# A change to a kernel

A Trainium2 kernel in Tile. Each change is traced through the code before it is run; then its result is given, and at the end why.

## The reference

~~~python
import math
import jax, jax.numpy as jnp
from jax import lax
import numpy as np
D_MODEL = 1024
BATCH = 1
SEQ = 1024
DEPTH = 2
N_A_LAYERS = DEPTH // 2
N_B_LAYERS = DEPTH - N_A_LAYERS
GLA_HEADS = 4
GLA_DK = D_MODEL // 2
GLA_DV = D_MODEL
GLA_HK = GLA_DK // GLA_HEADS
GLA_HV = GLA_DV // GLA_HEADS
GLA_GATE_RANK = 16
GLA_GATE_NORM = 16.0
GLA_CHUNK = 64
DIFF_HEADS = 8
DIFF_HD = D_MODEL // (2 * DIFF_HEADS)
DIFF_VD = 2 * DIFF_HD
DIFF_QK = DIFF_HEADS * 2 * DIFF_HD
DIFF_V = DIFF_HEADS * DIFF_VD
Q_BLOCK = 128
ROPE_THETA = 10000.0
D_FF = 2816
CONV_WIDTH = 3
EPS = 1e-6
kernel_name = 'yoco_gla_diffattn_convffn'
def rmsnorm(x, w):
    xf = x.astype(jnp.float32)
    y = xf * lax.rsqrt(jnp.mean(xf * xf, axis=-1, keepdims=True) + EPS)
    return (y * w.astype(jnp.float32)).astype(x.dtype)
def rope_tables(seq):
    pos = jnp.arange(seq, dtype=jnp.float32)
    inv = ROPE_THETA ** (-jnp.arange(0, DIFF_HD, 2, dtype=jnp.float32) / DIFF_HD)
    f = pos[:, None] * inv[None, :]
    emb = jnp.concatenate([f, f], axis=-1)
    return jnp.cos(emb), jnp.sin(emb)
def apply_rope(x, cos, sin):
    c = cos[None, :, None, None, :]
    s = sin[None, :, None, None, :]
    x1, x2 = jnp.split(x, 2, axis=-1)
    rot = jnp.concatenate([-x2, x1], axis=-1)
    return (x.astype(jnp.float32) * c + rot.astype(jnp.float32) * s).astype(x.dtype)
def gla_mix(h, w_qkvg, w_gk1, w_gk2, b_gk, onorm_w, w_o):
    B, S, _ = h.shape
    C = GLA_CHUNK
    N = S // C
    proj = h @ w_qkvg
    q, k, v, g = jnp.split(proj, [GLA_DK, 2 * GLA_DK, 2 * GLA_DK + GLA_DV], axis=-1)
    gk = jax.nn.log_sigmoid(((h @ w_gk1) @ w_gk2 + b_gk).astype(jnp.float32)) / GLA_GATE_NORM
    def heads_k(t):
        return t.astype(jnp.float32).reshape(B, N, C, GLA_HEADS, GLA_HK).transpose(0, 3, 1, 2, 4)
    q = heads_k(q) * (GLA_HK ** -0.5)
    k = heads_k(k)
    gk = heads_k(gk)
    v = v.astype(jnp.float32).reshape(B, N, C, GLA_HEADS, GLA_HV).transpose(0, 3, 1, 2, 4)
    b = jnp.cumsum(gk, axis=3)
    b_last = b[:, :, :, -1:, :]
    q_in = q * jnp.exp(b)
    k_in = k * jnp.exp(-b)
    k_end = k * jnp.exp(b_last - b)
    causal = jnp.tril(jnp.ones((C, C), dtype=bool))
    scores = jnp.einsum('bhncd,bhnjd->bhncj', q_in, k_in)
    scores = jnp.where(causal, scores, 0.0)
    o_intra = jnp.einsum('bhncj,bhnje->bhnce', scores, v)
    contrib = jnp.einsum('bhncd,bhnce->bhnde', k_end, v)
    decay = jnp.exp(b_last[:, :, :, 0, :])
    def step(state, inp):
        d, c = inp
        return d[..., None] * state + c, state
    init = jnp.zeros((B, GLA_HEADS, GLA_HK, GLA_HV), jnp.float32)
    _, s_prev = lax.scan(step, init, (jnp.moveaxis(decay, 2, 0), jnp.moveaxis(contrib, 2, 0)))
    s_prev = jnp.moveaxis(s_prev, 0, 2)
    o_inter = jnp.einsum('bhncd,bhnde->bhnce', q_in, s_prev)
    o = (o_intra + o_inter).transpose(0, 2, 3, 1, 4).reshape(B, S, GLA_HEADS, GLA_HV)
    o = rmsnorm(o.astype(h.dtype), onorm_w).reshape(B, S, GLA_DV)
    o = o * jax.nn.silu(g)
    return o @ w_o
def shared_kv(h, kv_norm_w, w_kv, cos, sin):
    B, S, _ = h.shape
    kv = rmsnorm(h, kv_norm_w) @ w_kv
    k, v = jnp.split(kv, [DIFF_QK], axis=-1)
    k = apply_rope(k.reshape(B, S, DIFF_HEADS, 2, DIFF_HD), cos, sin)
    v = v.reshape(B, S, DIFF_HEADS, DIFF_VD)
    return k, v
def diff_attn(h, k_sh, v_sh, w_q, lam_p, subln_w, w_o, lam_init, cos, sin):
    B, S, _ = h.shape
    q = apply_rope((h @ w_q).reshape(B, S, DIFF_HEADS, 2, DIFF_HD), cos, sin)
    lp = lam_p.astype(jnp.float32)
    lam = jnp.exp(jnp.sum(lp[0] * lp[1])) - jnp.exp(jnp.sum(lp[2] * lp[3])) + lam_init
    nqb = S // Q_BLOCK
    qb = jnp.moveaxis(q.reshape(B, nqb, Q_BLOCK, DIFF_HEADS, 2, DIFF_HD), 1, 0)
    kpos = jnp.arange(S)
    scale = DIFF_HD ** -0.5
    def block(args):
        qblk, i = args
        s = jnp.einsum('bqhcd,bkhcd->bhcqk', qblk, k_sh).astype(jnp.float32) * scale
        qpos = i * Q_BLOCK + jnp.arange(Q_BLOCK)
        mask = kpos[None, :] <= qpos[:, None]
        s = jnp.where(mask[None, None, None], s, -jnp.inf)
        p = jax.nn.softmax(s, axis=-1)
        a = p[:, :, 0] - lam * p[:, :, 1]
        return jnp.einsum('bhqk,bkhe->bqhe', a.astype(v_sh.dtype), v_sh)
    o = lax.map(block, (qb, jnp.arange(nqb)))
    o = jnp.moveaxis(o, 0, 1).reshape(B, S, DIFF_HEADS, DIFF_VD)
    o = rmsnorm(o, subln_w) * (1.0 - lam_init)
    return o.reshape(B, S, DIFF_V) @ w_o
def conv_ffn(h, w_in, conv_w, conv_b, w_out):
    S = h.shape[1]
    u = h @ w_in
    up = jnp.pad(u, ((0, 0), (CONV_WIDTH - 1, 0), (0, 0)))
    c = sum(up[:, j:j + S, :] * conv_w[j] for j in range(CONV_WIDTH)) + conv_b
    a, g = jnp.split(c, 2, axis=-1)
    return (jax.nn.silu(g) * a) @ w_out
def setup_inputs(seed: int = 0) -> dict:
    key = jax.random.key(seed)
    ks = jax.random.split(key, 24)
    def nrm(k, shape, scale):
        return jax.random.normal(k, shape, jnp.float32) * scale
    def gain(k, shape):
        return 1.0 + 0.02 * jax.random.normal(k, shape, jnp.float32)
    D = D_MODEL
    return {
        'x': nrm(ks[0], (BATCH, SEQ, D), 1.0),
        'attn_norm_w': gain(ks[1], (DEPTH, D)),
        'ffn_norm_w': gain(ks[2], (DEPTH, D)),
        'gla_w_qkvg': nrm(ks[3], (N_A_LAYERS, D, 2 * GLA_DK + 2 * GLA_DV), D ** -0.5),
        'gla_w_gk1': nrm(ks[4], (N_A_LAYERS, D, GLA_GATE_RANK), D ** -0.5),
        'gla_w_gk2': nrm(ks[5], (N_A_LAYERS, GLA_GATE_RANK, GLA_DK), GLA_GATE_RANK ** -0.5),
        'gla_b_gk': nrm(ks[6], (N_A_LAYERS, GLA_DK), 0.1),
        'gla_onorm_w': gain(ks[7], (N_A_LAYERS, GLA_HV)),
        'gla_w_o': nrm(ks[8], (N_A_LAYERS, GLA_DV, D), GLA_DV ** -0.5),
        'kv_norm_w': gain(ks[9], (D,)),
        'w_kv': nrm(ks[10], (D, DIFF_QK + DIFF_V), D ** -0.5),
        'diff_w_q': nrm(ks[11], (N_B_LAYERS, D, DIFF_QK), D ** -0.5),
        'diff_lambda': nrm(ks[12], (N_B_LAYERS, 4, DIFF_HD), 0.1),
        'diff_subln_w': gain(ks[13], (N_B_LAYERS, DIFF_VD)),
        'diff_w_o': nrm(ks[14], (N_B_LAYERS, DIFF_V, D), DIFF_V ** -0.5),
        'ffn_w_in': nrm(ks[15], (DEPTH, D, 2 * D_FF), D ** -0.5),
        'ffn_conv_w': nrm(ks[16], (DEPTH, CONV_WIDTH, 2 * D_FF), CONV_WIDTH ** -0.5),
        'ffn_conv_b': nrm(ks[17], (DEPTH, 2 * D_FF), 0.02),
        'ffn_w_out': nrm(ks[18], (DEPTH, D_FF, D), D_FF ** -0.5),
        'final_norm_w': gain(ks[19], (D,)),
    }
def reference(x, attn_norm_w, ffn_norm_w, gla_w_qkvg, gla_w_gk1, gla_w_gk2, gla_b_gk, gla_onorm_w, gla_w_o,
              kv_norm_w, w_kv, diff_w_q, diff_lambda, diff_subln_w, diff_w_o,
              ffn_w_in, ffn_conv_w, ffn_conv_b, ffn_w_out, final_norm_w):
    S = x.shape[1]
    cos, sin = rope_tables(S)
    h = x
    k_sh = None
    v_sh = None
    for l in range(DEPTH):
        if l == N_A_LAYERS:
            k_sh, v_sh = shared_kv(h, kv_norm_w, w_kv, cos, sin)
        a_in = rmsnorm(h, attn_norm_w[l])
        if l < N_A_LAYERS:
            h = h + gla_mix(a_in, gla_w_qkvg[l], gla_w_gk1[l], gla_w_gk2[l], gla_b_gk[l], gla_onorm_w[l], gla_w_o[l])
        else:
            j = l - N_A_LAYERS
            lam_init = 0.8 - 0.6 * math.exp(-0.3 * l)
            h = h + diff_attn(a_in, k_sh, v_sh, diff_w_q[j], diff_lambda[j], diff_subln_w[j], diff_w_o[j], lam_init, cos, sin)
        h = h + conv_ffn(rmsnorm(h, ffn_norm_w[l]), ffn_w_in[l], ffn_conv_w[l], ffn_conv_b[l], ffn_w_out[l])
    return rmsnorm(h, final_norm_w)
_drawn_inputs = setup_inputs
def setup_inputs(seed=0):
    import zlib
    import numpy as np
    out = dict(_drawn_inputs(seed))
    spreads = {}
    factors = {'ffn_norm_w': 2.716,
     'gla_onorm_w': 3.798,
     'kv_norm_w': 3.954,
     'diff_subln_w': 5.78,
     'final_norm_w': 2.83}
    for name, (base, spread) in spreads.items():
        noise = np.random.default_rng([zlib.crc32(name.encode()), seed]).standard_normal(out[name].shape)
        drawn = base * np.exp(spread * noise) if base else spread * noise
        out[name] = __import__('jax').numpy.asarray(drawn.astype(out[name].dtype))
    for name, factor in factors.items():
        out[name] = (out[name] * factor).astype(out[name].dtype)
    return out
~~~

## The kernel

This version passes the check below. Parts that the changes do not touch are left out, as marked.

~~~python
import math
from collections import deque
from contextlib import ExitStack
import concourse.bass as bass
import concourse.tile as tile
from concourse import mybir
from concourse._compat import with_exitstack
F32 = mybir.dt.float32
F32R = mybir.dt.float32r
BF16 = mybir.dt.bfloat16
AF = mybir.ActivationFunctionType
ALU = mybir.AluOpType
AX = mybir.AxisListType
P = 128
S = 1024
D = 1024
ND = D // P
NB = S // P
HALF = 512
# ... lines 20 to 25 stand in the diff
DORD = (0, 4, 1, 5, 2, 6, 3, 7)
T256 = 7
WIN = 4
LASTF = 4
EX = 2
SK = 1
PF = (4, 4)
CV = (2, 3, 4, 5)
# ... lines 34 to 39 left out
def trunk(
    ctx: ExitStack,
    tc: tile.TileContext,
    xT: bass.AP,
    gains: bass.AP,
    gk1: bass.AP,
    gk2: bass.AP,
    bgk: bass.AP,
    onorm: bass.AP,
    w_gla: bass.AP,
    w_go: bass.AP,
    w_in: bass.AP,
    conv: bass.AP,
    w_out: bass.AP,
    w_v: bass.AP,
    w_k: bass.AP,
    w_q: bass.AP,
    lam_p: bass.AP,
    subln: bass.AP,
    w_do: bass.AP,
    cos_t: bass.AP,
    sin_t: bass.AP,
    ident_t: bass.AP,
    maskb_t: bass.AP,
    out: bass.AP,
):
    nc = tc.nc
    PE, ACT, DVE, POOL = nc.tensor, nc.scalar, nc.vector, nc.gpsimd
# ... lines 68 to 74 stand in the diff
        count[0] += 1
        return f"{s}_{count[0]}"
    def U(name, dt=F32):
        return up.tile([P, 1026], dt, tag="u", name=uid(name))[:, 0:1024]
    def rawtile(name):
# ... lines 80 to 85 stand in the diff
        eng.tensor_tensor(out=o, in0=a, in1=b, op=op)
    def stt(eng, o, a, s, b, op0, op1):
        eng.scalar_tensor_tensor(out=o, in0=a, scalar=s, in1=b, op0=op0, op1=op1)
    def lo_of(eng, lo, x, hi, scale=1.0):
        stt(eng, lo, x, scale, hi.bitcast(F32), ALU.mult, ALU.subtract)
    ctx.enter_context(tc.manual_schedule(engines={PE.engine, ACT.engine, nc.sync.engine}))
    ACT.preload_act_table_set("natural_log_exp_and_others")
    gains_sb = const.tile([P, 6, ND], F32, name="gains_sb")
# ... lines 94 to 103 left out
    for hd in range(GH):
# ... lines 105 to 118 left out
    for hh in range(AH):
        plan.append((w_k[hh], (G_KV, 0, 8)))
        plan.append((w_q[hh], (G_ATTN1, 0, 8)))
# ... lines 122 to 124 left out
    loaded, ready = deque(), deque()
    nxt, pair, held = [0], [], [False]
    LOADS, AHEAD, WENG = 3, 2, DVE
    def emit_load():
# ... lines 129 to 131 left out
        for src in srcs:
            raws.append(rawtile("raw"))
            nc.sync.dma_start(raws[-1], src)
        loaded.append((raws, g))
    def emit_split(eng=None):
        eng = eng or WENG
# ... lines 138 to 142 left out
        raws, g = loaded.popleft()
# ... lines 144 to 147 left out
        raw, = raws
        hi = U("wh", F32R)
        lo = U("wl", F32R)
        if g is not None:
            gi, k0, nk = g
            rv = raw.rearrange("p (k n) -> p k n", k=nk)
            gb = gains_sb[:, gi, k0:k0 + nk].unsqueeze(2).broadcast_to([P, nk, 1024 // nk])
            tt(eng, rv, rv, gb, ALU.mult)
        ACT.activation(hi, raw, AF.Copy)
        if eng is POOL:
            tt(POOL, lo, raw, hi.bitcast(F32), ALU.subtract)
        else:
            lo_of(DVE, lo, raw, hi)
        ready.append((hi, lo))
    def halves(x, name, eng=None):
        t = U(name, F32R)
        ACT.activation(t[:, H(0)], x, AF.Copy)
        if eng is POOL:
            tt(POOL, t[:, H(1)], x, t[:, H(0)].bitcast(F32), ALU.subtract)
        else:
            lo_of(DVE, t[:, H(1)], x, t[:, H(0)])
        return t
    def sums(ra, rg):
        tmp = U("wt")
        a11, a12, a21, a22 = ra[:, H(0)], ra[:, H(1)], rg[:, H(0)], rg[:, H(1)]
        s1, s2 = tmp[:, H(0)], tmp[:, H(1)]
# ... lines 174 to 177 left out
    def pieces(ra, rg):
        a11, a12, s3, a22, s1, s2 = sums(ra, rg)
# ... lines 180 to 194 left out
        for a11, a12, s3, a22, s1, s2 in xs:
# ... lines 196 to 204 left out
    def prefetch(n, eng=None):
# ... lines 206 to 215 left out
    def proj_half(w, X, hf, ps=None, ks=range(ND)):
# ... lines 217 to 228 left out
    def rsqrt_begin(ssq_ps, n, width, eps=None):
        m = sm.tile([P, NB], F32, tag="rs_m", name=uid("rs_m"))[:, 0:width]
        y0 = sm.tile([P, NB], F32, tag="rs_y", name=uid("rs_y"))[:, 0:width]
        if eps is None:
            DVE.tensor_scalar(out=m, in0=ssq_ps, scalar1=1.0 / n, scalar2=EPS, op0=ALU.mult, op1=ALU.add)
        else:
            stt(DVE, m, ssq_ps, 1.0 / n, eps, ALU.mult, ALU.add)
        tt(POOL, y0, m, nhalf[:, 0:width], ALU.pow)
        return m, y0
    def rsqrt_end(y, width, m, y0):
        t = sm.tile([P, NB], F32, tag="rs_t", name=uid("rs_t"))[:, 0:width]
        tt(DVE, t, m, y0, ALU.mult)
        tt(DVE, t, t, y0, ALU.mult)
        DVE.tensor_scalar(out=t, in0=t, scalar1=-0.5, scalar2=1.5, op0=ALU.mult, op1=ALU.add)
        tt(DVE, y, y0, t, ALU.mult)
    def bcast_rows(col8, sl):
        ps = PS("rb")
        for i, b in enumerate(range(sl.start // P, sl.stop // P)):
            PE.matmul(ps[:, i * P:(i + 1) * P], col8[:, b:b + 1].broadcast_to([P, P]), ident, start=True, stop=True)
        return ps
    def split(x, scale=1.0, eng=DVE):
        xh = U("xh", F32R)
        xl = U("xl", F32R)
        ACT.activation(xh, x, AF.Copy, scale=scale)
        if eng is POOL:
            tt(POOL, xl, x, xh.bitcast(F32), ALU.subtract)
        else:
            lo_of(DVE, xl, x, xh, scale)
        return xh, xl
    class Norm:
        pool_adds = ND - 1
        def __init__(self, g=None, want_split=True):
            self.X, self.n, self.g, self.want = [], 0, g, want_split
        def add(self, x):
            d = self.n
            self.n += 1
            if self.want:
                self.X.append(split(x, scale=1.0 if self.g is None else gain(self.g, d)))
            if d == 0:
                self.acc = U("ssq")
                tt(POOL, self.acc, x, x, ALU.mult)
# ... lines 270 to 273 left out
        def finish1(self):
            st = PS("st")
            for b in range(NB):
                PE.matmul(st[:, b:b + 1], self.acc[:, b * P:(b + 1) * P], ones[:, 0:1], start=True, stop=True)
            self.rtok = sm.tile([P, NB], F32, tag="rtok", name=uid("rtok"), bufs=2)
            rsqrt_small(self.rtok, st[:, 0:NB], D, NB)
# ... lines 280 to 283 left out
    class Wide:
        def __init__(self, g, hs):
            self.g, self.hs, self.x = g, hs, {}
            self.acc = U("ssq")
            self.rtok = sm.tile([P, NB], F32, tag="rtok", name=uid("rtok"), bufs=2)
            self.f = {q: [] for q in ("11", "21", "22", "t1", "t2", "t3", "t4")}
        def add(self, d, hf, x):
# ... lines 291 to 295 left out
            else:
                sq = U("sq")[:, 0:HALF]
                ACT.activation(sq, b, AF.Square)
                tt(DVE, a, a, sq, ALU.add)
        def begin(self, hf):
            st = PS("st")
            for b in range(4 * hf, 4 * hf + 4):
                PE.matmul(st[:, b:b + 1], self.acc[:, b * P:(b + 1) * P], ones[:, 0:1], start=True, stop=True)
            self.rs = rsqrt_begin(st[:, 4 * hf:4 * hf + 4], D, 4)
        def end(self, hf):
            rsqrt_end(self.rtok[:, 4 * hf:4 * hf + 4], 4, *self.rs)
            self.ps = bcast_rows(self.rtok, H(hf))
        def scaled(self, d, hf):
            x = self.x[d][:, H(hf)]
            stt(DVE, x, x, gain(self.g, d), self.ps, ALU.mult, ALU.mult)
            return x
        def factor0(self, d):
            self.f["11" if d < ND // 2 else "21"].append(halves(self.scaled(d, 0), "xp"))
        def factors1(self):
            f, n = self.f, ND // 2
            a1, a2 = ([self.x[q * n + d][:, H(0)] for d in range(n)] for q in range(2))
            b2 = [self.scaled(n + d, 1) for d in range(n)]
            for d in range(n):
                f["22"].append(halves(b2[d], "xp"))
# ... lines 320 to 332 stand in the diff
            self.x.clear()
    class Late:
        def __init__(self, g, hs):
            self.g, self.hs, self.X, self.begun, self.ps = g, hs, [None] * ND, set(), {}
            self.acc = U("ssq")
            self.rtok = sm.tile([P, NB], F32, tag="rtok", name=uid("rtok"), bufs=2)
            self.rbc = U("rbc")
        def add(self, d, sl, x):
# ... lines 341 to 350 left out
            if self.X[d] is None:
                self.X[d] = (U("xh", F32R), U("xl", F32R)) if self.g is None else U("hg")
            t = self.X[d]
            if self.g is None:
                ACT.activation(t[0][:, sl], x, AF.Copy)
                lo_of(DVE, t[1][:, sl], x, t[0][:, sl])
            else:
                ACT.activation(t[:, sl], x, AF.Copy, scale=gain(self.g, d))
# ... lines 359 to 361 left out
        def begin(self, sl):
            st = PS("st")
            b0, b1 = sl.start // P, sl.stop // P
            for b in range(b0, b1):
                PE.matmul(st[:, b:b + 1], self.acc[:, b * P:(b + 1) * P], ones[:, 0:1], start=True, stop=True)
            self.rs = rsqrt_begin(st[:, b0:b1], D, b1 - b0)
        def end(self, sl):
            b0, b1 = sl.start // P, sl.stop // P
            rsqrt_end(self.rtok[:, b0:b1], b1 - b0, *self.rs)
        def spread(self, sl):
# ... lines 372 to 375 left out
            ACT.activation(self.rbc[:, sl], ps, AF.Copy)
            for q in range(0, sl.stop - sl.start, 256):
                self.ps[sl.start + q] = ps[:, q:q + 256]
        def finish2(self, sl):
            self.spread(sl)
            if self.g is not None:
                for q in range(sl.start, sl.stop, 256):
                    self.write(slice(q, q + 256), range(ND), (2, 5))
        def write(self, sl, ds, pool):
            for d in ds:
# ... lines 386 to 388 left out
                if d in pool:
                    tt(POOL, o, self.X[d][:, sl], self.rbc[:, sl], ALU.mult)
                else:
                    tt(DVE, o, self.X[d][:, sl], self.ps[sl.start], ALU.mult)
                if d % 2 == 1:
                    nc.sync.dma_start(out.rearrange("d p t -> p d t")[:, d - 1:d + 1, sl], self.o)
    hs = [[dram.tile([P, S], F32, name=f"hs{l}_{d}") for d in range(ND)] for l in range(2)]
    td = [[dram.tile([P, 7, 2, HALF], F32, name=f"td{l}_{j}") for j in range((NF // 2 + 1) // 2)] for l in range(2)]
    nm = Norm(G_ATTN0)
    X = nm.X
    tps, qps = [PS("pf"), PS("pf")], [PS("pf"), PS("pf")]
    AHEAD, LOADS = 0, 0
    for d in range(ND):
# ... lines 402 to 406 left out
        for hf in range(2):
            if d == 0:
                proj_half(ws, X, hf, tps[hf], [d])
                continue
            for j, x in enumerate(X[d]):
                PE.matmul(tps[hf], wg[:, d], x[:, H(hf)], start=False, stop=(d == ND - 1 and j == 1))
# ... lines 413 to 439 left out
    class Decay:
        def __init__(self, hd):
            self.hd = hd
        def gate(self):
            bias = bgk_sb[:, self.hd:self.hd + 1]
# ... lines 445 to 528 left out
            sg = sm.tile([P, GV], F32, tag="t256", name=uid("sg"), bufs=T256)
# ... lines 530 to 563 left out
                s = sm.tile([P, GV], F32, tag="t256", name=uid("state"), bufs=T256)
# ... lines 565 to 571 left out
            junk = sm.tile([P, GV], F32, tag="t256", name=uid("junk"), bufs=T256)
# ... lines 573 to 599 left out
    def gate_rank():
# ... lines 601 to 603 left out
        ACT.activation(T, tf, AF.Copy)
# ... lines 605 to 612 left out
    for hd in range(GH):
# ... lines 614 to 632 left out
    def og_load(k):
        t = rawtile("ogr")
        nc.sync.dma_start(t, od[k // 2][:, k % 2])
        O.append(split(t))
    for k in range(OGP):
        after(GH - 1, 12 - OGP + k, og_load, k)
    def run_side(u):
        for f, a in side.pop(u, ()):
            f(*a)
    for hd in range(GH):
        begin(hd)
        for u in range(12):
            if u < 2:
                hds[hd].q(u)
            elif u < 4:
# ... lines 648 to 651 left out
    del X
    nf = Wide(G_FFN0, hs[0])
    wos = [take() for _ in range(4)]
    pss = [PS("wo") for _ in range(4)]
# ... lines 656 to 662 left out
    for e in range(2):
        oh, ol = U("oh", F32R), U("ol", F32R)
        for j in range(2):
            src = prev.og[j][:, H(e)]
            ACT.activation(oh[:, H(j)], src, AF.Copy)
            lo_of(DVE, ol[:, H(j)], src, oh[:, H(j)])
        O.append((oh, ol))
    hx = []
    for hf in range(2):
        for d in range(ND):
# ... lines 673 to 675 left out
                if d >= 4:
                    wos.append(take())
            elif d == ND - 1:
                prefetch(PF[0])
            t = hx[d]
            ps = proj_half(wos[d], O, hf, *((pss[d], range(ND - 2, ND)) if hf == 0 and d < 4 else ()))
            tt(DVE, t[:, H(hf)], ps, t[:, H(hf)], ALU.add)
# ... lines 683 to 695 stand in the diff
    def ffn(l, nm, g):
        nonlocal AHEAD
        nonlocal LOADS
        F = nm.f
        FS = ("11", "t2", "21", "t3", "t1", "t4", "22")
        up_tiles = {}
        def mid(i, n, o):
            ua, ug = up_tiles[i]
            a1, a2, g1, g2 = (t[:, 2 + q * HALF:2 + (q + 1) * HALF] for t in (ua, ug) for q in range(2))
            if i < 2:
                if n == 0:
                    ACT.activation(g1, o, AF.Copy)
                elif n == 2:
                    tt(DVE, a1, o, g1, ALU.add)
                elif n == 6:
                    ACT.activation(a2, o, AF.Copy)
                elif n == 4:
                    ACT.activation(g2, o, AF.Copy)
                    tt(DVE, a2, o, a2, ALU.add)
                elif n == 1:
                    tt(DVE, g1, o, g1, ALU.add)
                    tt(POOL, a2, a2, g1, ALU.add)
                elif n == 3:
# ... lines 719 to 723 left out
            if n == 0:
                ACT.activation(a1, o, AF.Copy)
            elif n == 1:
                tt(DVE, a2, o, a1, ALU.add)
            elif n == 2:
                tt(DVE, a1, o, a1, ALU.add)
            elif n == 3:
                tt(DVE, g1, o, a2, ALU.add)
            elif n == 4:
                tt(DVE, g2, o, g1, ALU.add)
                tt(DVE, a2, o, a2, ALU.add)
            elif n == 5:
# ... lines 736 to 738 left out
        def product(i, n):
            if n == 0:
                ut = [up.tile([P, 1026], F32, tag="u", name=uid("u")) for _ in range(2)]
# ... lines 742 to 745 left out
            o = PS("pf")
            fs = F[FS[n]]
            for k in range(ND // 2):
                wh, wl = w[:, k * P:(k + 1) * P], w[:, HALF + k * P:HALF + (k + 1) * P]
                xh, xl = fs[k][:, H(0)], fs[k][:, H(1)]
                PE.matmul(o, wh, xh, start=(k == 0), stop=False)
                PE.matmul(o, wl, xh, start=False, stop=False)
                PE.matmul(o, wh, xl, start=False, stop=(k == ND // 2 - 1))
            return o
        def conv_0(f, ut):
            c = U("c")
            ACT.activation(c, ut[:, 2:2 + S], AF.Identity, scale=cv[:, l, f, 2:3], bias=cv[:, l, f, 3:4])
            return c
        def conv_1(f, ut, c):
            stt(DVE, c, ut[:, 1:1 + S], cv[:, l, f, 1:2], c, ALU.mult, ALU.add)
            stt(DVE, c, ut[:, 0:S], cv[:, l, f, 0:1], c, ALU.mult, ALU.add)
# ... lines 762 to 766 left out
        def conv_g0(i):
            cg[i] = conv_0(NF + i, up_tiles[i][1])
            conv_1(NF + i, up_tiles.pop(i)[1], cg[i])
        def conv_g1(i):
            gt = cg.pop(i)
            ACT.activation(gt, gt, AF.Silu)
            a = ca.pop(i)
            tt(DVE, a, a, gt, ALU.mult)
# ... lines 775 to 907 left out
        for g_, (n, j) in enumerate(steps):
# ... lines 909 to 948 left out
            if l == 1 and n == 6 and j == NJ - LASTF - 1:
                for d in range(4):
                    x = ht[d][:, H(0)]
                    tt(DVE, x, acc.pop((n, d)), x, ALU.add)
# ... lines 953 to 960 left out
        parts = [H(0)] if l == 0 else [slice(0, 256), slice(256, 512)]
# ... lines 962 to 977 left out
    nkv = ffn(0, nf, None)
    AHEAD = 2
    lp = U("lp")[:, 0:4 * HD].rearrange("p (a d) -> p a d", a=4)
    nc.sync.dma_start(lp, lam_p.rearrange("p (a d) -> p a d", a=4))
    sub_sb = const.tile([P, 1], F32, name="sub_sb")
    nc.sync.dma_start(sub_sb, subln)
    maskb = const.tile([P, P], BF16, name="maskb")
    identb = const.tile([P, P], BF16, name="identb")
    DVE.tensor_copy(identb, ident)
    mraw = U("mraw")[:, 0:P]
# ... lines 988 to 993 stand in the diff
        tt(DVE, lj[:, j], lp[:, 2 * j], lp[:, 2 * j + 1], ALU.mult)
    DVE.tensor_reduce(out=ls, in_=lj, axis=AX.X, op=ALU.add)
    le = sm.tile([P, 2], F32, tag="le", name="le", bufs=1)
    ACT.activation(le, ls, AF.Exp)
    nlam = const.tile([P, 1], F32, name="nlam")
    tt(DVE, nlam, le[:, 1:2], le[:, 0:1], ALU.subtract)
    DVE.tensor_scalar(out=nlam, in0=nlam, scalar1=-LAM_INIT, scalar2=None, op0=ALU.add)
    sub_w = const.tile([P, 1], F32, name="sub_w")
    DVE.tensor_scalar(out=sub_w, in0=sub_sb, scalar1=1.0 - LAM_INIT, scalar2=None, op0=ALU.mult)
    vd = [dram.tile([NB, P, 512], F32, name=f"vd{c}") for c in range(2)]
    kd = [dram.tile([P, S], F32, name=f"kd{i}") for i in range(AH)]
    qd = [dram.tile([P, S], F32, name=f"qd{i}") for i in range(AH)]
    def v_block(c, n, ws):
        vp = PS("vp")
        tk = slice(n * P, (n + 1) * P)
        for k in range(ND):
            xh, xl = X[k]
            wh = ws[k // 2][0][:, H(k % 2)]
            wl = ws[k // 2][1][:, H(k % 2)]
            PE.matmul(vp, xh[:, tk], wh, start=(k == 0), stop=False)
            PE.matmul(vp, xh[:, tk], wl, start=False, stop=False)
            PE.matmul(vp, xl[:, tk], wh, start=False, stop=(k == ND - 1))
        return vp
    def v_out(c, n, vp):
        vt = U("vt")[:, 0:512]
        ACT.activation(vt, vp, AF.Copy, scale=nkv.rtok[:, n:n + 1])
        nc.sync.dma_start(vd[c][n], vt)
    vws = {}
    def v_unit(c, k, n):
        if k == 0:
            vws[c] = [take() for _ in range(4)]
# ... lines 1025 to 1029 left out
    for c in range(2):
        for k, n in enumerate((4, 5, 6, 7, 0, 1, 2, 3)):
# ... lines 1032 to 1038 left out
            v_out(*pend.pop(0))
# ... lines 1040 to 1043 left out
    nc.sync.dma_start(sinr, sin_t)
    tt(POOL, cosr, cosr, nkv.rbc, ALU.mult)
    tt(POOL, sinr, sinr, nkv.rbc, ALU.mult)
    rp, tails, stores = {}, deque(), deque()
    def rope_end(eng=None):
        eng = eng or SIDE
        while stores:
            nc.sync.dma_start(*stores.popleft())
        while tails:
            dst, y, xw = tails.popleft()
            tt(eng, xw, xw, sinr, ALU.mult)
            tt(eng, y, y, xw, ALU.add)
            stores.append((dst, y))
    def rope_unit(dst, sc, hf, part):
        rope_end()
        if hf == 0 and part == 0:
            rp["w"] = take()
            rp["xsb"] = U("xsb")
            rp["y"] = U("y")
        xsb, y = rp["xsb"], rp["y"]
        ps = rp["ps"] = proj_half(rp["w"], X, hf, rp["ps"] if part else None, range(4 * part, 4 * part + 4))
        if part == 0:
            return
        ACT.activation(xsb[:, H(hf)], ps, AF.Copy, scale=sc)
        stt(DVE, y[:, H(hf)], ps, sc, cosr[:, H(hf)], ALU.mult, ALU.mult)
        if hf == 0:
# ... lines 1070 to 1169 stand in the diff
            self.al[p] = [U("al", F32R) for _ in range(nt)]
            c0 = ((2 * p + 1) % 4) * 256
            for t in (self.ah[p][-1], self.al[p][-1]):
# ... lines 1173 to 1179 stand in the diff
                for b in range(nbk):
                    kb = 4 * t + b
                    PE.transpose(tp[:, b * P:(b + 1) * P], a[:, kb * P:(kb + 1) * P], ident)
                src = tp[:, 0:nbk * P].rearrange("p (b q) -> p b q", q=P)
                dh = self.ah[p][t].rearrange("p (b q) -> p b q", q=256)[:, 0:nbk, j * P:(j + 1) * P]
                dl = self.al[p][t].rearrange("p (b q) -> p b q", q=256)[:, 0:nbk, j * P:(j + 1) * P]
                ACT.activation(dh, src, AF.Copy)
                lo_of(DVE, dl, src, dh)
        def values(self, p):
            pv = PS("pv")
            nk = 2 * p + 2
            ah, al = self.ah.pop(p), self.al.pop(p)
            for kb in range(nk):
                t, c0 = kb // 4, (kb % 4) * 256
                vs = slice(kb * VD, (kb + 1) * VD)
                PE.matmul(pv[:, 0:256], self.vh[:, vs], ah[t][:, c0:c0 + 256], start=(kb == 0), stop=False)
                PE.matmul(pv[:, 0:256], self.vl[:, vs], ah[t][:, c0:c0 + 256], start=False, stop=False)
                PE.matmul(pv[:, 0:256], self.vh[:, vs], al[t][:, c0:c0 + 256], start=False, stop=(kb == nk - 1))
            sq = sm.tile([P, 256], F32, tag="t256", name=uid("osq"), bufs=T256)
            ACT.activation(sq, pv[:, 0:256], AF.Square)
            ACT.activation(self.osb[:, p * 256:(p + 1) * 256], pv[:, 0:256], AF.Copy)
            self.sq[p] = sq
        def squares(self, p):
            st = PS("sv")
            sq = self.sq.pop(p)
            for j in range(2):
                PE.matmul(st[:, j:j + 1], sq[:, j * P:(j + 1) * P], ones[:, 0:1], start=True, stop=True)
# ... lines 1207 to 1213 stand in the diff
            for hf in range(2):
                stt(DVE, self.osb[:, H(hf)], self.osb[:, H(hf)], sub_w, bcast_rows(self.ro, H(hf)), ALU.mult, ALU.mult)
    osp = [dram.tile([P, S], F32, name=f"osp{i}") for i in range(AH - 2)]
    h, on, wdo = {}, [], {}
    n1 = Wide(G_FFN1, hs[1])
    def residual(d):
        X[d] = None
        t = U("h")
        nc.sync.dma_start(t, hs[1][d])
        h[d] = t
    osr = deque()
    def o_load(q):
        t = U("osr")
        nc.sync.dma_start(t, osp[q])
        osr.append(t)
    def o_split():
        on.append(split(osr.popleft(), eng=OE))
    def wo_unit(g, d, hf, ks=range(4)):
# ... lines 1232 to 1237 stand in the diff
            ops[u] = PS("dwo")
        o = ops[u]
        sl = H(hf)
        for k in ks:
            wd = slice(k * 2 * P + e * P, k * 2 * P + e * P + P)
            a, b = on[4 * g + k]
            PE.matmul(o, wh[:, wd], a[:, sl], start=(k == 0), stop=False)
            PE.matmul(o, wl[:, wd], a[:, sl], start=False, stop=False)
            PE.matmul(o, wh[:, wd], b[:, sl], start=False, stop=(k == 3))
        if 3 not in ks:
            return
        ops[u] = None
        tt(DVE, h[d][:, sl], o, h[d][:, sl], ALU.add)
        if g == 1:
            n1.add(d, hf, h[d])
        if hf == 1:
            if e == 1:
                del wdo[g, j]
            if d == ND - 1:
                on[4 * g:4 * g + 4] = [None] * 4
    steps = AH * NB
    OE = POOL
# ... lines 1260 to 1268 stand in the diff
        for e, *x in todo.get(j, ()):
            e(*x)
    WENG, SIDE = DVE, POOL
    fill = {s: [] for s in range(-2, steps)}
    def spread(units, s0, s1):
        n = s1 - s0 + 1
        for s in range(n):
            fill[s0 + s] += units[len(units) * s // n:len(units) * (s + 1) // n]
    spread([u for a in range(2, AH) for u in kq_units(a)], -2, KQE)
    fill[KQE + 1].append((rope_end, RE))
    fill[KQE + 2].append((rope_end,))
    spread([(o_load, q) for q in range(4)], OL, OL + 1)
    spread([(o_split,) for q in range(4)], OS, OS + 1)
    spread([(residual, d) for d in DORD], RS, RS + 1)
    spread([(o_load, q) for q in (4, 5)], steps - 4, steps - 3)
    spread([(wo_unit, 0, d, hf) for d in DORD for hf in range(2)], WOB, steps - 1)
    for s in range(-2, steps + 5):
        a, i = divmod(s + 2, NB)
        if a < AH:
            hd = heads[a]
# ... lines 1289 to 1292 left out
        if 0 <= s - 1 < steps and j % 2 == 1:
            heads[b].values(j // 2)
        b, j = divmod(s, NB)
        if 0 <= s < steps:
            heads[b].turn(j)
        if 0 <= s + 1 < steps:
            b, j = divmod(s + 1, NB)
            heads[b].combine(j)
            if j % 2 == 0:
                heads[b].clear(j // 2)
        if a < AH:
# ... lines 1304 to 1325 stand in the diff
            b, j = divmod(s - 2, NB)
            if j % 2 == 1:
                heads[b].squares(j // 2)
            if j == NB - 1:
                heads[b].norm1()
        if 0 <= s - 3 < steps:
            b, j = divmod(s - 3, NB)
            if j == NB - 1:
                heads[b].norm2()
        if 0 <= s - 4 < steps:
            b, j = divmod(s - 4, NB)
            if j == NB - 1:
                hd = heads.pop(b)
                hd.finish()
                if b < AH - 2:
                    nc.sync.dma_start(osp[b], hd.osb)
                elif b == AH - 2:
                    last = [split(hd.osb, eng=POOL)]
                else:
                    last.append(split(hd.osb))
        if s == steps - 1:
            AHEAD, LOADS, WENG = 2, 3, DVE
            o_split()
            o_split()
            on.append(last[0])
        if steps <= s < steps + 3:
            for d in DORD[2 * (s - steps):2 * (s - steps) + 2]:
                wo_unit(1, d, 0, range(3))
    on.append(last[1])
    for hf in range(2):
        for u, d in enumerate(DORD):
            if hf == 1 and u == ND - 1:
# ... lines 1358 to 1371 stand in the diff
    f = {k: np.asarray(v) for k, v in inputs.items()}
    a = {}
    c = np.ascontiguousarray
    a["xT"] = c(f["x"][0].T.reshape(ND, P, S))
    def pd(v):
        return v.reshape(-1, P).T
    a["gains"] = c(np.concatenate([pd(f["attn_norm_w"][0]), pd(f["ffn_norm_w"][0]), pd(f["ffn_norm_w"][1]),
                                   pd(f["kv_norm_w"]), pd(f["attn_norm_w"][1]), pd(f["final_norm_w"])], axis=1))
    def kt(w, k0=0, nk=ND):
        return w.reshape(ND, P, -1)[k0:k0 + nk].transpose(1, 0, 2).reshape(P, -1)
    g1 = f["gla_w_gk1"][0]
    pad = np.zeros((D, P), np.float32)
# ... lines 1384 to 1387 left out
    pad = np.zeros((P, GH * GK), np.float32)
# ... lines 1389 to 1391 left out
    a["bgk"] = c(f["gla_b_gk"][0].reshape(GH, P).T)
    a["onorm"] = c(np.broadcast_to(f["gla_onorm_w"][0][None], (P, GV)))
    w = f["gla_w_qkvg"][0]
    ch = []
    for hd in range(GH):
        ch.append(kt(w[:, hd * GK:(hd + 1) * GK]))
        ch.append(kt(w[:, 512 + hd * GK:512 + (hd + 1) * GK]))
        vg = np.concatenate([w[:, 1024 + hd * GV:1024 + (hd + 1) * GV], w[:, 2048 + hd * GV:2048 + (hd + 1) * GV]], axis=1)
        for j in range(4):
            ch.append(kt(vg, 2 * j, 2))
    a["w_gla"] = c(np.stack(ch))
    def cols(w):
        return c(np.stack([kt(w[:, i * P:(i + 1) * P]) for i in range(w.shape[1] // P)]))
    a["w_go"] = cols(f["gla_w_o"][0])
    a["w_in"] = c(np.stack([cols(f["ffn_w_in"][l]) for l in range(2)]))
    cw = np.concatenate([f["ffn_conv_w"], f["ffn_conv_b"][:, None]], axis=1)
    a["conv"] = c(cw.reshape(2, 4, 2 * NF, P).transpose(3, 0, 2, 1).reshape(P, -1))
# ... lines 1409 to 1418 stand in the diff
    freq = (10000.0 ** (-np.arange(0, HD, 2, dtype=np.float64) / HD)).astype(np.float32)
    ang = (np.arange(S, dtype=np.float32)[None, :] * freq[:, None]).astype(np.float64)
# ... lines 1421 to 1427 stand in the diff
_INS = ["xT", "gains", "gk1", "gk2", "bgk", "onorm", "w_gla", "w_go", "w_in", "conv", "w_out", "w_v", "w_k", "w_q",
        "lam_p", "subln", "w_do", "cos_t", "sin_t", "ident_t", "maskb_t"]
def kernel(**inputs):
    import numpy as np
    import concourse.bacc as _bacc
    from concourse.bass_utils import run_bass_kernel_spmd as _run
    a = _layout(inputs)
# ... lines 1435 to 1444 left out
    o = np.asarray(r.results[0]["out_0"])
    return np.ascontiguousarray(o.reshape(D, S).T)[None]
~~~

## The check

Each version is built for the chip and then run in the instruction-level simulator with its race detector on. The run must end, and the outputs must be finite and agree with the reference within bounds. A version can fail by a data race, a semaphore race, a deadlock, NaN or inf, wrong values, a read of memory that it has not written, or a refusal by the build. The simulator fills memory that was never written with NaN and refuses most reads of bytes that still belong to an earlier tile. Tile gives a tile its slot at its first write; tiles of one tag take their slots in the order in which the code first writes them, while other ready work may be reordered; a deadlock over slots is found when the kernel is built.

## Change 1, to the kernel above

~~~diff
--- before.py
+++ after.py
@@ -20,6 +20,7 @@
 EPS = 1e-6
 GH, GK, GV, GR = 4, 128, 256, 16
 AH, HD, VD = 8, 64, 128
+HR = HD // 2
 DFF = 2816
 NF = DFF // P
 NSLOT = 44
@@ -68,7 +69,8 @@
     const = ctx.enter_context(tc.tile_pool(name="const", bufs=1))
     up = ctx.enter_context(tc.tile_pool(name="up", bufs=NSLOT))
     sm = ctx.enter_context(tc.tile_pool(name="sm", bufs=3))
-    pp = ctx.enter_context(tc.tile_pool(name="pp", bufs=8, space=bass.MemoryType.PSUM))
+    banks = ctx.enter_context(ExitStack())
+    pp = banks.enter_context(tc.tile_pool(name="pp", bufs=8, space=bass.MemoryType.PSUM))
     dram = ctx.enter_context(tc.tile_pool(name="dram", bufs=1, space=bass.MemoryType.DRAM))
     count = [0]
     def uid(s):
@@ -80,6 +82,12 @@
         return up.tile([P, 1024], F32, tag="raw", name=uid(name), bufs=4)
     def PS(name):
         return pp.tile([P, 512], F32, tag="p", name=uid(name))
+    def PS2(name):
+        return pp.tile([P, 1024], F32, tag="p2", name=uid(name), bufs=2)
+    def pool_of_banks(name, n):
+        nonlocal pp
+        banks.close()
+        pp = banks.enter_context(tc.tile_pool(name=name, bufs=n, space=bass.MemoryType.PSUM, reuse_waits="tile"))
     def H(hf):
         return slice(hf * HALF, (hf + 1) * HALF)
     def tt(eng, o, a, b, op):
@@ -320,13 +328,13 @@
             b1 = [self.scaled(d, 1) for d in range(n)]
             for d in range(n):
                 tt(DVE, a1[d], b1[d], a1[d], ALU.subtract)
-                tt(POOL, b1[d], b2[d], b1[d], ALU.subtract)
                 f["t1"].append(halves(a1[d], "xp"))
             for d in range(n):
                 tt(DVE, a1[d], b2[d], a1[d], ALU.subtract)
                 f["t2"].append(halves(a1[d], "xp"))
             for d in range(n):
-                f["t3"].append(halves(b1[d], "xp", POOL))
+                tt(DVE, b1[d], b2[d], b1[d], ALU.subtract)
+                f["t3"].append(halves(b1[d], "xp"))
             for d in range(n):
                 tt(DVE, a2[d], a2[d], a1[d], ALU.subtract)
                 f["t4"].append(halves(a2[d], "xp"))
@@ -683,13 +691,13 @@
             nf.add(DORD[d], hf, t)
             if hf == 1:
                 wos[d] = None
-                if d == 0:
+                if d == 1:
                     nf.begin(0)
-                elif d == 1:
+                elif d == 2:
                     nf.end(0)
-                elif d < 6:
-                    nf.factor0(d - 2)
-                    nf.factor0(d + 2)
+                elif 3 <= d < 7:
+                    nf.factor0(d - 3)
+                    nf.factor0(d + 1)
     del O, wos, pss, t, hx
     cv = const.tile([P, 2, 2 * NF, 4], F32, name="cv")
     nc.sync.dma_start(cv, conv.rearrange("p (l f c) -> p l f c", l=2, c=4))
@@ -988,6 +996,7 @@
     nc.sync.dma_start(mraw, maskb_t)
     DVE.tensor_copy(maskb, mraw)
     X = nkv.X
+    pool_of_banks("pa", 4)
     ls = sm.tile([P, 2], F32, tag="ls", name="ls", bufs=1)
     lj = U("lj")[:, 0:2 * HD].rearrange("p (a d) -> p a d", a=2)
     for j in range(2):
@@ -1070,100 +1079,75 @@
             return
         rp.clear()
         xw = U("xw")
-        for q in range(2):
-            nc.sync.dma_start(xw[q * HD:(q + 1) * HD], xsb[HD - q * HD:P - q * HD])
+        for r in range(0, P, HR):
+            nc.sync.dma_start(xw[r:r + HR], xsb[r ^ HR:(r ^ HR) + HR])
         tails.append((dst, y, xw))
     def kq_units(hh):
         return [(rope_unit, dst, sc, hf, part) for dst, sc in ((kd[hh], 1.0), (qd[hh], HD ** -0.5))
                 for hf in range(2) for part in range(2)]
     class Attn:
         def __init__(self, hh):
-            self.KS, self.q, self.qb = [], [], {}
+            self.qk, self.raw = {}, {}
             self.p, self.ah, self.al, self.sp, self.sq = {}, {}, {}, {}, {}
-            self.hh, self.raw, self.vraw = hh, deque(), deque()
+            self.hh = hh
         def load(self, j):
+            r = rawtile("st")
+            self.raw[j] = r
             if j < 2:
-                r = U("q2")
-                self.q.append(r)
-            else:
-                r = rawtile("st")
-                (self.raw if j < 4 else self.vraw).append(r)
-            if j < 4:
-                src = (qd, kd)[j // 2][self.hh].rearrange("(a c r) s -> c a r s", a=2, c=2)[j % 2]
-                nc.sync.dma_start(r[0:HD], src)
-                nc.sync.dma_start(r[HD:P], src)
+                nc.sync.dma_start(r, (qd, kd)[j][self.hh])
             else:
                 e = (self.hh % 4) * VD
                 nc.sync.dma_start(r.rearrange("p (b e) -> p b e", e=VD),
                                   vd[self.hh // 4].rearrange("b p e -> p b e")[:, :, e:e + VD])
-        def k_stack(self):
-            r = self.raw.popleft()
-            hi = U("sh", F32R)
-            ACT.activation(hi, r, AF.Copy)
-            tt(SIDE, hi[HD:P], r[HD:P], hi[HD:P].bitcast(F32), ALU.subtract)
-            self.KS.append(hi)
+        def qk_split(self, j):
+            self.qk[j] = split(self.raw.pop(j), eng=SIDE)
         def v_split(self):
-            self.vh, self.vl = split(self.vraw.popleft(), eng=SIDE)
-        def q_split(self, i):
-            qs = slice(i * P, (i + 1) * P)
-            qh = sm.tile([P, 2 * P], F32R, tag="t256", name=uid("qh"), bufs=T256)
-            ql = sm.tile([P, 2 * P], F32R, tag="t256", name=uid("ql"), bufs=T256)
-            for c in range(2):
-                o = slice(c * P, (c + 1) * P)
-                ACT.activation(qh[:, o], self.q[c][:, qs], AF.Copy)
-                tt(POOL, ql[:, o], self.q[c][:, qs], qh[:, o].bitcast(F32), ALU.subtract)
-            self.qb[i] = qh, ql
+            self.vh, self.vl = split(self.raw.pop(2), eng=SIDE)
         def begin(self):
             self.osb = U("osb")
             self.ss = sm.tile([P, NB], F32, tag="ss", name=uid("ss"), bufs=2)
-            self.s2 = sm.tile([P, NB], F32, tag="s2", name=uid("s2"), bufs=2)
+            self.s1, self.s2 = (sm.tile([P, NB], F32, tag="s2", name=uid("s2"), bufs=4) for _ in range(2))
         def scores(self, i):
             L = (i + 1) * P
-            qh, ql = self.qb.pop(i)
+            qs = slice(i * P, (i + 1) * P)
+            (qh, ql), (kh, kl) = self.qk[0], self.qk[1]
             nch = 2 if L > HALF else 1
-            self.sp[i] = sps = [], []
+            ts = [PS2("sp") for _ in range(nch)]
+            self.sp[i] = ts if nch == 2 else [ts[0][:, H(0)], ts[0][:, H(1)]], ts
+            sps = [[x[:, H(t)] for t in range(nch)] for x in ts] if nch == 2 else [[ts[0][:, H(c)]] for c in range(2)]
+            for t in range(nch):
+                l = min(L - t * HALF, HALF)
+                n = max(l, 256)
+                diag = t == nch - 1
+                ks = slice(t * HALF, t * HALF + n)
+                for j, (q, k) in enumerate(((qh, kh), (ql, kh), (qh, kl))):
+                    for c in range(2):
+                        r = slice(c * HD, (c + 1) * HD)
+                        PE.matmul(sps[c][t][:, 0:n], q[r, qs], k[r, ks], start=(j == 0), stop=(j == 2 and not diag))
             for c in range(2):
-                for t in range(nch):
-                    sp = PS("sp")
-                    sps[c].append(sp)
-                    l = min(L - t * HALF, HALF)
-                    n = max(l, 256)
-                    ks = self.KS[c][:, t * HALF:t * HALF + n]
-                    diag = t == nch - 1
-                    PE.matmul(sp[:, 0:n], qh[:, c * P:(c + 1) * P], ks, start=True, stop=False)
-                    PE.matmul(sp[:, 0:n], ql[:, c * P:(c + 1) * P], ks, start=False, stop=not diag)
-                    if diag:
-                        PE.matmul(sp[:, l - P:l], identb, maskb, start=False, stop=True)
+                PE.matmul(sps[c][-1][:, l - P:l], identb, maskb, start=False, stop=True)
         def weights(self, i):
             L = (i + 1) * P
-            sps = self.sp.pop(i)
-            mx = sm.tile([P, 2, 2], F32, tag="mx", name=uid("mx"))
-            sums = sm.tile([P, 2, 2], F32, tag="sums", name=uid("sums"))
+            sps, ts = self.sp.pop(i)
+            mx = sm.tile([P, 2], F32, tag="mx", name=uid("mx"))
             if L <= HALF:
                 e = U("e")
                 es = [e[:, H(0)], e[:, H(1)]]
+                DVE.reduce_max(mx, ts[0].rearrange("p (c k) -> p c k", c=2)[:, :, 0:L], axis=AX.X, negate=True)
             else:
                 es = [U("e"), U("e")]
-            for c in range(2):
-                for t, sp in enumerate(sps[c]):
-                    DVE.reduce_max(mx[:, c, t:t + 1], sp[:, 0:min(L - t * HALF, HALF)], axis=AX.X, negate=True)
+            for c, s in enumerate((self.s1, self.s2)):
                 if L > HALF:
-                    tt(DVE, mx[:, c, 0:1], mx[:, c, 0:1], mx[:, c, 1:2], ALU.min)
-                for t, sp in enumerate(sps[c]):
-                    l = min(L - t * HALF, HALF)
-                    ACT.activation(es[c][:, t * HALF:t * HALF + l], sp[:, 0:l], AF.Exp, bias=mx[:, c, 0:1],
-                                   accum_out=sums[:, c, t:t + 1])
-            self.p[i] = es, sums
+                    DVE.reduce_max(mx[:, c:c + 1], sps[c][:, 0:L], axis=AX.X, negate=True)
+                ACT.activation(es[c][:, 0:L], sps[c][:, 0:L], AF.Exp, bias=mx[:, c:c + 1], accum_out=s[:, i:i + 1])
+            self.p[i] = es
         def combine(self, i):
             L = (i + 1) * P
-            es, sums = self.p[i]
-            if L > HALF:
-                tt(DVE, sums[:, :, 0], sums[:, :, 0], sums[:, :, 1], ALU.add)
+            es = self.p[i]
             rc = sm.tile([P, 2], F32, tag="rc", name=uid("rc"))
-            DVE.reciprocal(rc[:, 0:1], sums[:, 1, 0:1])
-            stt(DVE, rc[:, 1:2], sums[:, 0, 0:1], nlam, rc[:, 0:1], ALU.mult, ALU.mult)
+            DVE.reciprocal(rc[:, 0:1], self.s2[:, i:i + 1])
+            stt(DVE, rc[:, 1:2], self.s1[:, i:i + 1], nlam, rc[:, 0:1], ALU.mult, ALU.mult)
             stt(DVE, es[0][:, 0:L], es[1][:, 0:L], rc[:, 1:2], es[0][:, 0:L], ALU.mult, ALU.add)
-            stt(DVE, self.s2[:, i:i + 1], sums[:, 0, 0:1], EPS, sums[:, 0, 0:1], ALU.mult, ALU.mult)
         def clear(self, p):
             nt = (2 * p + 2 + 3) // 4
             self.ah[p] = [U("ah", F32R) for _ in range(nt)]
@@ -1173,7 +1157,7 @@
                 POOL.memset(t[:, c0:c0 + P].bitcast(F32), 0.0)
         def turn(self, i):
             p, j = divmod(i, 2)
-            a = self.p.pop(i)[0][0]
+            a = self.p.pop(i)[0]
             for t in range((i + 4) // 4):
                 nbk = min(4, i + 1 - 4 * t)
                 tp = PS("tp")
@@ -1207,7 +1191,8 @@
             DVE.tensor_copy(self.ss[:, 2 * p:2 * p + 2], st[:, 0:2])
         def norm1(self):
             self.ro = sm.tile([P, NB], F32, tag="ro", name=uid("ro"), bufs=2)
-            self.rs = rsqrt_begin(self.ss, VD, NB, self.s2)
+            stt(DVE, self.s1, self.s1, EPS, self.s1, ALU.mult, ALU.mult)
+            self.rs = rsqrt_begin(self.ss, VD, NB, self.s1)
         def norm2(self):
             rsqrt_end(self.ro, NB, *self.rs)
         def finish(self):
@@ -1232,6 +1217,9 @@
         e, j = divmod(d, 4)
         if (g, j) not in wdo:
             wdo[g, j] = take() + ([None] * 4,)
+            if g == 1 and j < 2:
+                t = PS2("dwo")
+                wdo[g, j][2][0], wdo[g, j][2][2] = t[:, H(0)], t[:, H(1)]
         wh, wl, ops = wdo[g, j]
         u = e * 2 + hf
         if ops[u] is None:
@@ -1260,9 +1248,8 @@
     KQE, OL, OS, RS, WOB, RE = 48, 47, 49, 49, 51, DVE
     AHEAD, LOADS = 1, 2
     heads = {0: Attn(0)}
-    todo = {0: [(heads[0].load, 4)], 6: [(heads[0].load, 2), (heads[0].load, 3)], 8: [(heads[0].k_stack,)],
-            9: [(heads[0].k_stack,), (heads[0].v_split,)], 10: [(heads[0].load, 0), (heads[0].load, 1)],
-            14: [(heads[0].q_split, 0)], 15: [(heads[0].q_split, 1)]}
+    todo = {0: [(heads[0].load, 2)], 6: [(heads[0].load, 1)], 9: [(heads[0].qk_split, 1), (heads[0].v_split,)],
+            10: [(heads[0].load, 0)], 13: [(heads[0].qk_split, 0)]}
     SIDE = DVE
     for j, (f, *args) in enumerate(kq_units(0) + kq_units(1)):
         f(*args)
@@ -1304,22 +1291,16 @@
             hd.weights(i)
             if i == 1 and a > 0:
                 hd.v_split()
-            if i < NB - 2:
-                hd.q_split(i + 2)
             if a + 1 < AH:
-                if i == 3:
+                if i == 2:
                     heads[a + 1] = Attn(a + 1)
+                    heads[a + 1].load(1)
+                if i == 4:
+                    heads[a + 1].load(0)
+                    heads[a + 1].qk_split(1)
+                if i == 6:
+                    heads[a + 1].qk_split(0)
                     heads[a + 1].load(2)
-                    heads[a + 1].load(3)
-                if i == 5:
-                    heads[a + 1].load(0)
-                    heads[a + 1].load(1)
-                if i in (5, 6):
-                    heads[a + 1].k_stack()
-                if i >= 6:
-                    heads[a + 1].q_split(i - 6)
-                if i == 7:
-                    heads[a + 1].load(4)
         for f, *args in fill.pop(s, ()):
             f(*args)
         if 0 <= s - 2 < steps:
@@ -1358,14 +1339,15 @@
                 prefetch(PF[1])
             wo_unit(1, d, hf, range(3 if hf == 0 and u < 6 else 0, 4))
             if hf == 1:
-                if u == 0:
+                if u == 1:
                     n1.begin(0)
-                elif u == 1:
+                elif u == 2:
                     n1.end(0)
-                elif u < 6:
-                    n1.factor0(u - 2)
-                    n1.factor0(u + 2)
+                elif 3 <= u < 7:
+                    n1.factor0(u - 3)
+                    n1.factor0(u + 1)
     h.clear()
+    pool_of_banks("pf", 8)
     ffn(1, n1, G_FINAL)
 def _layout(inputs):
     import numpy as np
@@ -1409,10 +1391,8 @@
     a["w_out"] = c(f["ffn_w_out"].reshape(2, NF, P, D))
     wkv = f["w_kv"]
     a["w_v"] = c(np.stack([kt(wkv[:, 1024 + g * 512:1024 + (g + 1) * 512], 2 * j, 2) for g in range(2) for j in range(4)]))
-    def rope_cols(w):
-        return cols(w.reshape(D, AH, 2, 2, HD // 2).transpose(0, 1, 3, 2, 4).reshape(D, D))
-    a["w_k"] = rope_cols(wkv[:, :1024])
-    a["w_q"] = rope_cols(f["diff_w_q"][0])
+    a["w_k"] = cols(wkv[:, :1024])
+    a["w_q"] = cols(f["diff_w_q"][0])
     a["lam_p"] = c(np.broadcast_to(f["diff_lambda"][0].reshape(1, -1), (P, 4 * HD)))
     a["subln"] = c(f["diff_subln_w"][0][:, None])
     a["w_do"] = c(f["diff_w_o"][0].reshape(2, 4, P, 2, 4, P).transpose(0, 4, 2, 1, 3, 5).reshape(ND, P, D))
@@ -1421,7 +1401,7 @@
     co = np.cos(ang).astype(np.float32)
     si = np.sin(ang).astype(np.float32)
     a["cos_t"] = c(np.concatenate([co, co, co, co]))
-    a["sin_t"] = c(np.concatenate([-si, -si, si, si]))
+    a["sin_t"] = c(np.concatenate([-si, si, -si, si]))
     a["ident_t"] = np.eye(P, dtype=np.float32)
     a["maskb_t"] = np.where(np.arange(P)[None, :] > np.arange(P)[:, None], np.float32(NEG), np.float32(0)).astype(np.float32)
     return a
~~~

### Trace

1. The diff, in order.
 - `HR = 32` is a new constant.
 - The PSUM pool moves into its own `ExitStack`, `banks`. `PS2` gives 2-bank tiles (tag `p2`, 2 bufs). `pool_of_banks` closes the pool and opens another.
 - `factors1`: the `b2 - b1` subtraction moves from POOL to DVE and to after `t2`.
 - First wo loop: `begin(0)`, `end(0)` and `factor0` each come one trip later.
 - `pool_of_banks("pa", 4)` comes before the v projection, and `pool_of_banks("pf", 8)` before `ffn(1, ...)`.
 - `rope_unit`: the rotate DMA works in 32-partition blocks. `rope_cols` goes and the `sin_t` signs change.
 - `Attn`: q and k are split whole into U tiles, scores run with K=64 on partitions 0-63 and 64-127, and softmax runs on a 2-bank tile. `s1` is added on tag `s2`, now with bufs=4.
 - `wo_unit`: hf 0 of g 1, j<2 takes halves of one `PS2` tile.
 - `todo` and the per-head load schedule change: k at i=2, q at i=4 (was i=5), v at i=6.
 - Last wo loop: the same one-trip delay.

2. PSUM total. Pool "pa" holds 4 tiles of tag `p` (1 bank each) and 2 of `p2` (4 KiB, 2 banks each): 4 + 4 = 8 banks, the whole 16 KiB. "pf" has 8 single banks. Does a tile survive a close? `nkv.ps` slices are read only by `write`, which runs only under `self.g is not None`, and `ffn(0, nf, None)` passes no gain. `n1.ps` is last read by `factor0`, whose trips u=3..6 give d=0..3 and 4..7, before `pool_of_banks("pf", 8)`. The effect of `reuse_waits="tile"` is not printed and is not counted either way.

3. `factors1`. After the `t1` loop b1 is untouched. `t2` forms `b2 - a1` from b2 and a1 only. Then `b1 = b2 - b1` gives the same value as before, and `t4` uses a2 and a1. The `xp` order t1, t2, t3, t4 is kept. The delayed `factor0` calls still visit every d once: 3, 4, 5, 6 give 0..3 and 4..7.

4. RoPE layout. With plain columns a head holds rows [c0 x1, c0 x2, c1 x1, c1 x2], 32 each. `xsb[r ^ HR]` for r=0, 32, 64, 96 reads blocks at 32, 0, 96, 64, which are the partners. Signs `[-si, si, -si, si]` give -x2 to x1 rows and x1 to x2 rows. The values agree with `apply_rope`.

5. Scores. Could two row tiles write one bank? For i=0, nch=1: c=0 goes to `ts[0][:, H(0)]` and c=1 to `ts[0][:, H(1)]`, two banks. For i=4, nch=2: c picks the tile and t the half, again distinct banks for the two c. The Trainium skill's PSUM page forbids two different row tiles in one bank at once; here each row tile has its own bank. The mask matmul is issued after the loop and its `l` is the last chunk's: at i=4, l=128, columns 0:128 of the second half; at i=7, l=512, columns 384:512. `start` is set only at j=0 for each bank. Operands q and k both start at partition 0 or 64.

6. Softmax. i=0: `ts[0]` viewed as [128, 2, 512], columns 0:128 reduced to mx [128, 2], matching shapes. i=7: `sps[c][:, 0:1024]` spans two banks, read by VectorE and ScalarE. `accum_out` writes column i of s1 or s2, all eight written before `norm1` squares s1 in place. s1 and s2 are two tiles per head, with 4 bufs for two heads.

7. Raw slots. At most two `st` tiles are held (i=4, between `load(0)` and `qk_split(1)`), against LOADS=2 for weights and 4 slots. In `todo` two are held at j=6..9, where three were before.

8. First heads' DRAM order. A store leaves two `rope_end` calls after its tail is queued: one call computes, the next sends. kd[0]'s tail is queued at j=3, computed at j=4, sent at j=5; `load(1)` is at j=6. qd[0]'s tail is queued at j=7, sent at j=9; `load(0)` is at j=10, so both reads come after the writes.

9. Later heads: is qd[a+1] sent before `heads[a + 1].load(0)` at i=4? The units of heads 2..7 number 6·8 = 48, spread over s=-2..48, so n=51. With s' = s+2, the units of step s' are `[48*s'//51 : 48*(s'+1)//51]`. Head h has units 8(h-2)..8(h-2)+7, q being the last four. Its q tail is queued by unit 8(h-2)+7, computed at the start of the next unit, and sent at the start of unit 8(h-2)+9. The load for head h is at a=h-1, i=4, so s' = 8(h-1)+4. Inside one iteration the `if a < AH` block precedes `for f, *args in fill.pop(s, ())`.
 - h=2: sent by unit 9, s'=10; load at s'=12. In order.
 - h=4: unit 25 at s'=27 (slice 25:26); load at s'=28. In order by one step.
 - h=5: unit 33 is in slice 48·36//51=33 to 48·37//51=34, so s'=36. The load is at 8·4+4 = 36, the same iteration, and it stands before the fill.
 - h=6: unit 41 in slice 41:42, s'=44; load at s'=44. Same inversion.
 - h=7: unit 47 is at s'=50 (s=48). `fill[KQE + 1]` computes at s=49 and `fill[KQE + 2]` sends at s=50; the load is at s'=52, s=50, again before it.

10. Does another line send qd[5] earlier? Stores leave only through `rope_end`, called by `rope_unit` and the two extra fill entries. At the end of s'=35, unit 32 has run (slice 32:33): it computed the tail and put `(qd[5], y)` in `stores`, nothing more. The old code loaded q at i=5, s'=37, one step after unit 33, which explains why it passed. Lines 1289-1292 are unseen, but the printed schedule sends nothing there.

11. Consequence. `nc.sync.dma_start(r, (qd, kd)[j][self.hh])` reads `qd[5]`, a DRAM tile with no writer yet in program order. Dependency tracking can only make the later store wait for this load, not the reverse; sync is also in manual order. So the load takes never-written bytes, deterministically. The simulator holds NaN there.

12. The k loads: h=7's kd is sent by unit 45 at s'=48, load at a=6, i=2, s'=50. For h=5, unit 29 is at s'=31, load at s'=34. k is in order; only q moved too early. V comes from `vd`, complete before the heads.

13. `wo_unit` with `PS2`: u = e·2+hf, so entries 0 and 2 are hf 0 of e=0 and 1, in separate banks. Both `p2` slots come free after the last `weights`, at s=61, and g=1 starts at s=64.

14. Weighing: the q load of head 5 ahead of its store is certain on every schedule, recurs for heads 6 and 7, and is met before any NaN could reach an output. The forecast is a read of memory never written.

Verdict before the run: it reads memory that it has not written, or goes out of bounds (chance of passing: 4 in 100).

### Result

The version produced NaN or inf.

~~~text
NonfiniteError: qd5_8651 has 131072 nan elements, 100%
~~~

## Trying a fix

Step 9 of the trace found this fault: `qd5` is head 5's q tile, and its 131072 nan elements are all 128·1024 of `qd[5]`, read at s'=36 before the store. `load(0)` must follow the fill for heads 5, 6 and 7 alike; `i == 5` does so.

~~~diff
--- before.py
+++ after.py
@@ -1297,6 +1297,7 @@
                     heads[a + 1].load(1)
                 if i == 4:
+                    heads[a + 1].qk_split(1)
+                if i == 5:
                     heads[a + 1].load(0)
-                    heads[a + 1].qk_split(1)
                 if i == 6:
                     heads[a + 1].qk_split(0)
~~~

Heads 5, 6 and 7 now load q at s'=37, 45 and 53, after stores at 36, 44 and 52; heads 2 to 4 gain one more step. `qk_split(0)` stays at i=6. At most one `st` tile is held where two were, so the four raw slots suffer no more pressure. The build already passed slot allocation. What remains is a fault in the attention or the second `ffn` that the stop at `qd5` hid. Chance of passing: 84 in 100.

The patched version passed the check.

The run confirms the cause and the patch; the patched version was not run on a chip. It cures the fault: the q load follows the store. It gives up the one-step-earlier q load, leaving one step before `qk_split(0)`. A smaller `KQE` could mend it too, so "must follow the fill" holds for `KQE` = 48. "At most one `st` tile is held" is true of later heads; `todo` still holds two at j=6..9. The stop at `qd5` had also left unchecked the values made before it, such as those of the first `ffn` and of RoPE, so "What remains" named too little.

## Why change 1 failed

The deciding rule is program order: a load that comes before its store in program order gets no dependency on it. The DRAM tile has no earlier writer in program order, and a wait can only hold the later store back.

What protected these lines in the passing kernel was the q load at `i == 5`, one step after the send for heads 5, 6 and 7.

A chip would read stale DRAM and be harmed too (not run).

The trace in hindsight. The checker reported NaN content of a DRAM tile, not an unwritten read as the verdict had forecast. Step 9 decided it. Step 10 confirmed that no other printed line stores `qd[5]` first; it rested partly on left-out lines.

Recounted: slices 33:34 at 36 and 41:42 at 44, the send for head 7 at s=50, and the k sends at 31 and 48 all hold, so steps 9 and 12 stand. Step 2's "last read by `factor0`" holds only for the tile that `end(0)` makes: `factors1` also reads `self.ps`, through `scaled(d, 1)`, at a call that is not printed.

The patched version loads q at 37, 45 and 53, after the sends at 36, 44 and 52. Its pass also settles in the simulator the doubts over `reuse_waits="tile"` and the two PSUM pools, of which step 2 left the first to unseen behaviour.

To carry over. When a load moves earlier, or its store later, in a software-pipelined schedule, compute for each head or other unit of work the step at which the deferred store is actually sent, and settle ties by the order of blocks within one iteration.
